# A change to a kernel

A Trainium2 kernel in raw Bass. Each change is traced through the code before it is run; then its result is given, and at the end why.

## The inputs

From the reference program:

~~~python
D_MODEL = 1024
BATCH = 1
SEQ = 512
DEPTH = 1
DEC_BATCH = 1
DEC_SEQ = 512
PAST_LEN = 128
RET_HEADS = 4
RET_DK = 128
RET_DV = 256
RET_CHUNK = 128
ATT_GROUPS = ((128, 1), (512, 4), (2048, 16))
ATT_HEADS_PER_GROUP = 8
ATT_HEADS = ATT_HEADS_PER_GROUP * len(ATT_GROUPS)
ATT_DH = 64
N_EXPERTS = 16
EC_CAPACITY_FACTOR = 2
EXPERT_HIDDEN = 2048
ROPE_THETA = 10000.0
EPS = 1e-6
N_BRANCHES = 2
RQ = RET_HEADS * RET_DK
RV = RET_HEADS * RET_DV
AQ = ATT_HEADS * ATT_DH
A_OUT = ATT_HEADS_PER_GROUP * ATT_DH
IN_COLS = 2 * RQ + 2 * RV + 3 * AQ + N_BRANCHES * D_MODEL
kernel_name = "hybrid_retention_dilated_attn_ec_moe_encoder"
_drawn_inputs = setup_inputs
def setup_inputs(seed: int = 0) -> dict:
    key = jax.random.key(seed)
    ks = jax.random.split(key, 20)
    f32 = jnp.float32
    def nrm(k, shape, scale):
        return jax.random.normal(k, shape, f32) * scale
    base_decay = jnp.log(1.0 - 2.0 ** (-5.0 - jnp.arange(RET_HEADS, dtype=f32)))
    return {
        "x_prompt": nrm(ks[0], (BATCH, SEQ, D_MODEL), 1.0),
        "x_sample": nrm(ks[1], (DEC_BATCH, DEC_SEQ, D_MODEL), 1.0),
        "norm_mix": 1.0 + nrm(ks[2], (DEPTH, D_MODEL), 0.02),
        "w_in": nrm(ks[3], (DEPTH, D_MODEL, IN_COLS), D_MODEL ** -0.5),
        "ret_log_decay_fwd": base_decay[None] * jnp.exp(nrm(ks[4], (DEPTH, RET_HEADS), 0.1)),
        "ret_log_decay_bwd": base_decay[None] * jnp.exp(nrm(ks[5], (DEPTH, RET_HEADS), 0.1)),
        "ret_norm": 1.0 + nrm(ks[6], (DEPTH, RV), 0.02),
        "w_ret_out": nrm(ks[7], (DEPTH, RV, D_MODEL), RV ** -0.5),
        "w_att_out": nrm(ks[8], (DEPTH, A_OUT, D_MODEL), A_OUT ** -0.5),
        "w_out": nrm(ks[9], (DEPTH, D_MODEL, D_MODEL), D_MODEL ** -0.5),
        "norm_ffn": 1.0 + nrm(ks[10], (DEPTH, D_MODEL), 0.02),
        "w_router": nrm(ks[11], (DEPTH, D_MODEL, N_EXPERTS), D_MODEL ** -0.5),
        "w_exp_gate": nrm(ks[12], (DEPTH, N_EXPERTS, D_MODEL, EXPERT_HIDDEN), D_MODEL ** -0.5),
        "w_exp_up": nrm(ks[13], (DEPTH, N_EXPERTS, D_MODEL, EXPERT_HIDDEN), D_MODEL ** -0.5),
        "w_exp_down": nrm(ks[14], (DEPTH, N_EXPERTS, EXPERT_HIDDEN, D_MODEL), EXPERT_HIDDEN ** -0.5),
        "norm_final": 1.0 + nrm(ks[15], (D_MODEL,), 0.02),
    }
def setup_inputs(seed=0):
    import zlib
    import numpy as np
    out = dict(_drawn_inputs(seed))
    spreads = {}
    factors = {'norm_mix': 3.18, 'ret_norm': 4.974, 'norm_ffn': 3.349, 'norm_final': 2.857}
    for name, (base, spread) in spreads.items():
        noise = np.random.default_rng([zlib.crc32(name.encode()), seed]).standard_normal(out[name].shape)
        drawn = base * np.exp(spread * noise) if base else spread * noise
        out[name] = __import__('jax').numpy.asarray(drawn.astype(out[name].dtype))
    for name, factor in factors.items():
        out[name] = (out[name] * factor).astype(out[name].dtype)
    return out
~~~

## The kernel

This version passes the check below. Parts that the changes do not touch are left out, as marked.

~~~python
from contextlib import ExitStack, contextmanager
import numpy as np
import concourse.bass as bass
from concourse import mybir
F32 = mybir.dt.float32
F32R = mybir.dt.float32r
BF16 = mybir.dt.bfloat16
F16 = mybir.dt.float16
U32 = mybir.dt.uint32
ALU = mybir.AluOpType
ACT = mybir.ActivationFunctionType
AXX = mybir.AxisListType.X
P = 128
D = 1024
KC = D // P
T = 512
NB = 2
NT = T // P
RH, RDK, RDV = 4, 128, 256
NG, HG, DH = 3, 8, 64
HP = HG // 2
# ... lines 22 to 26 left out
MASKED = -1.0e30
NA, NBC, NC = 256, 384, 256
COLS = NC // P
UNIT = KC * NBC
# ... lines 31 to 36 left out
PER_BATCH = {"proj": 120, "mix": 8, "lo": 12}
# ... lines 38 to 43 left out
NORM2_PLACE = (0, 3, 1, 2)
WARM_START, WARM_FIRST, WARM_GATHER, WARM_SPLIT, WARM_NORM = 3, 1, 6, 2, 4
# ... lines 46 to 51 left out
START = 1
class Tally:
    def __init__(self, slots=1):
        self.slots, self.items, self.laps, self.k = slots, 0, 0, 0
# ... lines 56 to 64 left out
def rolled(eng, count, tallies, per):
    with eng.Fori(0, count) as i:
        kept = {}
        for name, t in tallies.items():
            step = per.get(name, 0)
# ... lines 70 to 97 left out
def attention_schedule(tail):
    extra = {0: (("T", 3),), 1: (("U", 3),), 2: (("V",), ("G",)), 3: (("K", 0), ("K", 1)),
             4: (("K", 2), ("K", 3)), 5: (("O", 0), ("O", 1)), 6: (("O", 2), ("O", 3)),
             9: (("A", 0),), 10: (("A", 1),)} if tail else {}
    out, behind = [], []
    for n in range(NG * NT):
        g, i = divmod(n, NT)
        out.append(("P", g, i))
        if i < len(PIECES):
            out.append(("W", i))
# ... lines 108 to 110 left out
        behind.append(("R", g, i))
    return out
def opening_schedule(follows):
    words = attention_schedule(False)
# ... lines 115 to 124 stand in the diff
              (2, 0): (("B", 3),)}
    for word in words[words.index(("P", 1, 0)):]:
        first.append(word)
        if word[0] == "R":
            first.extend(behind.pop(word[1:], ()) if word[1] > 0 else ())
    return first
def closing_schedule(last):
    ahead = () if last else (("X", 0), ("X", 1), ("X", 2), ("X", 3), ("F", 0), ("F", 1), ("F", 2))
    out = []
# ... lines 134 to 143 stand in the diff
EARLY = 6
def column_schedule(first):
    if first:
        return [("C", 0, 0), ("T", 3), ("C", 0, 1), ("U", 3), ("C", 1, 0), ("V",), ("G",), ("C", 1, 1),
                ("K", 0), ("K", 1), ("C", 3, 0), ("K", 2), ("K", 3), ("C", 3, 1),
                ("O", 0), ("O", 1), ("O", 2), ("O", 3), ("c", 2, 0), ("A", 0), ("A", 1), ("c", 2, 1),
                ("C", 2, 0), ("C", 2, 1)]
    return [("C", u, cc) for u in COLUMN_UNITS for cc in range(COLS)]
def hybrid_encoder(nc, x, w_a, w_b, w_c, w_ca, w_d, w_router, gain_c, gain_rows, decays, norm_final,
                   w_gate, w_up, w_down, ident_c, rope_r_c, rope_a_c, mask0_c, mask12_c, dist_c,
                   normed, y, out):
    ctx = ExitStack()
    with ctx:
        base = 16512
        cursor = [base]
        def put(name, shape, dt, at=None):
            size = int(np.prod(shape[1:])) * {F32: 4, F32R: 4, U32: 4, BF16: 2, F16: 2}[dt]
            size = -(-size // 32) * 32
            place = cursor[0] if at is None else at
            if at is None:
                cursor[0] += size
            return nc.alloc_sbuf_tensor_at(name, shape, dt, offset=place), place, size
        ident, _, _ = put("ident", [P, P], F32)
# ... lines 167 to 179 left out
        ms = small[:, 4:8]
# ... lines 181 to 189 left out
        x_rstd = small[:, 60:64]
# ... lines 191 to 195 left out
        half_ms = small[:, 16:20]
        half_bias = small[:, 28:32]
        eps = small[:, 42:43]
        row_ms = small[:, 60:61]
        row_inv = small[:, 61:62]
        h_hi, h_at, _ = put("h_hi", [P, KC, T], F32R)
# ... lines 202 to 204 left out
        att_t, att_at, _ = put("att_t", [P, HP, T], F32)
        xr, _, _ = put("xr", [P, NT, D], F32, at=h_at)
        q_lo, _, _ = put("q_lo", [P, T], F32R, at=att_at + 4 * T * (HP - 1))
        gain_row, _, _ = put("gain_row", [P, D], F32, at=att_at)
        gain_ffn, _, _ = put("gain_ffn", [P, D], F32, at=att_at + 4 * D)
        w_at = cursor[0]
# ... lines 211 to 213 left out
        slots = 4 * UNIT
        d_hi, d_lo = (put(n, [P, 2 * UNIT], F32R, at=w_at + at * slots)[0] for n, at in (("d_hi", 2), ("d_lo", 4)))
        last_hi, last_lo = (put(n, [P, KC * NC], F32R, at=h_at + 4 * KC * T + at * 4 * KC * NC)[0]
# ... lines 217 to 224 stand in the diff
        area = cursor[0]
        qk_t = [put(f"qk_t{g}", [P, 2, T], F32 if g else F32R)[0] for g in range(NG)]
        v_a = [put(f"v_a{g}", [P, RES, P], F32)[0] for g in range(NG)]
# ... lines 228 to 230 left out
        rqk_lo, _, _ = put("rqk_lo", [P, 2, T], F32R, at=ret_at + 4 * T * (KC - 2))
# ... lines 232 to 237 left out
        sd, _, sd_size = put("sd", [P, NT, T], F32, at=prob_at + 8192)
# ... lines 239 to 243 left out
        r_hi, _, _ = put("r_hi", [P, KC, T], F32R)
# ... lines 245 to 249 left out
        norm2, _, _ = put("norm2", [P, NT, D], F32)
        xr2, _, _ = put("xr2", [P, NT, D], F32)
# ... lines 252 to 303 left out
        bank = [ctx.enter_context(nc.psum_tensor(f"bank{i}", [P, 2, 512], F32)) for i in range(4)]
        ps_proj, ps_tr, ps_sc, ps_out = bank
# ... lines 306 to 309 left out
        s_ident = sem("identity_loaded")
# ... lines 311 to 324 left out
        s_proj_free = [sem(f"projection_read{i}") for i in range(2)]
# ... lines 326 to 339 left out
        s_ms = sem("mean_square_ready")
        s_bias = sem("half_mean_square_scaled")
        s_std = sem("deviation_ready")
# ... lines 343 to 415 left out
        def all_read(eng, frees, t, but=0):
            done = Tally(2)
            done.items, done.laps, done.k = t.items, t.laps, t.k - but
            eng.wait_ge(frees[0], START + done.lap + done.slot)
            eng.wait_ge(frees[1], START + done.lap)
        def natural(i):
            return slice(i * P, (i + 1) * P)
        def head_rows(a):
            return slice(DH * a, DH * (a + 1))
# ... lines 425 to 427 left out
        def tile_read(eng, proj):
            eng.wait_ge(s_proj_free[proj.slot], START + proj.lap + 1)
        def all_stored(eng, count):
            for each in (*s_store_x, *s_store_n):
                eng.wait_ge(each, 16 * count)
        def thirds(a, groups):
            return a.rearrange("p (g h d) -> p g h d", g=groups, h=2)
        x_res = x.rearrange("b i p d -> b (i p) d").rearrange("b (q r) d -> b r q d", r=RES)
        y_res, normed_res = (a.rearrange("(b q r) d -> b r q d", b=NB, r=RES) for a in (y, normed))
# ... lines 437 to 443 stand in the diff
                sp.wait_ge(s_wlo[w.slot], START + w.lap)
                sp.dma_start(w_raw[w.slot][:, 0:size], src).then_inc(s_wraw[w.slot], 16)
                w.k += 1
            def load_retention(h):
                load_unit(w_a[h, 0], KC * NA)
                for part in range(2):
                    sp.wait_ge(s_wlo[w.slot], START + w.lap)
                    half = KC // 2 * NA
                    sp.dma_start(w_raw[w.slot][:, 0:2 * half].rearrange("p (u n) -> p u n", u=2),
# ... lines 453 to 458 left out
            def load_tokens(b, tiles):
                for i in tiles:
                    sp.dma_start(xt[:, i, :], x_res[b, i]).then_inc(s_x[i], 16)
            def load_first_unit(part):
                if part == 0:
                    sp.wait_ge(s_wlo[w.slot], START + w.lap)
                lo, hi = OPENING[part]
                last = part == len(OPENING) - 1
                sp.dma_start(w_raw[w.slot][:, NBC * lo:NBC * hi], w_b[0, 0][:, NBC * lo:NBC * hi])\
                    .then_inc(s_wraw[w.slot] if last else s_wpart[part], 16)
# ... lines 469 to 474 stand in the diff
                load_first_unit(0)
                load_first_unit(1)
# ... lines 477 to 479 left out
                if b == 0:
                    load_tokens(0, range(2, NT))
                    sp.dma_start(rope_a[:, :, :, :], rope_a_c).then_inc(s_angles, 16)
                load_unit(w_b[0, 1], KC * NBC)
                if b == 0:
                    for dst, src in ((rope_r[:, :, :, :], rope_r_c), (mask0[:, :], mask0_c),
                                     (mask12[:, :], mask12_c), (dist[:, :, :], dist_c), (gain[:, :], gain_c),
                                     (decay_all[:, :, :], decays), (router[:, :, :], w_router)):
                        sp.dma_start(dst, src).then_inc(s_tables, 16)
# ... lines 489 to 500 left out
                sp.wait_ge(s_proj, done + GATES_DONE)
                apart(sp, s_apart_sp)
                for i in range(NT):
                    sp.dma_start(xr[:, i, :], x_res[b, i]).then_inc(s_xr[i], 16)
                sp.wait_ge(s_proj, done + ATT_OUT_DONE)
                apart(sp, s_apart_sp)
                sp.dma_start(gain_ffn[:, :], gain_rows[1]).then_inc(s_gain2, 16)
                if b < NB - 1:
                    sp.dma_start(gain_row[:, :], gain_rows[0]).then_inc(s_gain, 16)
                load_unit(w_d[2], KC * NC)
                load_unit(w_d[3], KC * NC)
                if b < NB - 1:
                    sp.wait_ge(s_proj, done + COLUMNS_DONE)
                    apart(sp, s_apart_sp)
                    load_tokens(b + 1, range(NT))
            sp.wait_ge(s_proj, START + NB * PER_BATCH["proj"])
            sp.dma_start(final_gain[:, :], norm_final).then_inc(s_final_gain, 16)
            mt = {"raw": Tally(RAW_SLOTS), "unit": Tally()}
            def load_expert_unit(src):
                raw, unit = mt["raw"], mt["unit"]
                if unit.k >= RAW_SLOTS:
                    if unit.k == RAW_SLOTS:
                        sp.wait_ge(s_gather, 16)
                    sp.wait_ge(s_mlo, unit.n(1 - RAW_SLOTS))
# ... lines 525 to 549 left out
            sp.wait_ge(s_added, 16 * (NE - 1))
            for i in range(NB * NT):
                sp.dma_start(y_tile[i][:, :], y[P * i:P * (i + 1), :]).then_inc(s_y[i], 16)
            for i in range(NB * NT):
                sp.wait_ge(s_yout, i + 1)
                sp.dma_start(out[i // NT, i % NT], y_tile[i][:, :]).then_inc(s_stored[i % 2], 16)
            sp.wait_ge(s_rows_stored, 16)
        @block.gpsimd
        def _(pool):
            for each in primed:
                pool.sem_inc(each, START)
# ... lines 561 to 567 left out
            def split_piece(size, part):
                lo, hi = PIECES[part]
                cols = slice(size // 8 * lo, size // 8 * hi)
# ... lines 571 to 594 left out
            def seam_step(what, arg, b):
                if what == "D":
# ... lines 597 to 600 left out
                    if half == 1:
                        tile_read(pool, proj)
                        apart(pool, s_apart_pool)
                        pool.dma_start(y_res[b, i], xr2[:, i, :]).then_inc(s_store_x[i], 16)
# ... lines 605 to 609 left out
                elif what == "M":
# ... lines 611 to 613 left out
                    pool.dma_start(normed_res[b, i], norm2[:, NORM2_PLACE[i], :]).then_inc(s_store_n[i], 16)
# ... lines 615 to 678 left out
            for each in s_stored:
                pool.wait_ge(each, 16 * NB * NT // 2)
# ... lines 681 to 689 left out
        def _(pe):
            t = some("w", "proj", "tr", "sc", "out", "rope", "ret", "step", "half", "turned")
            w, proj, tr, sc, outs = t["w"], t["proj"], t["tr"], t["sc"], t["out"]
            def project_values(part, i):
                tile = Tally(2)
                tile.items, tile.laps, tile.k = proj.items, proj.laps, proj.k + (i if part == 0 else 0)
                wh, wl = (a[w.slot][:, 0:KC * NA].rearrange("p (u c n) -> p c u n", u=2, n=NA) for a in (w_hi, w_lo))
                if part == 0 and i < 2:
                    pe.wait_ge(s_proj_free[tile.slot], START + tile.lap)
# ... lines 699 to 701 left out
                sums = (ps_proj[:, tile.slot, :], ps_out[:, tile.slot, :])[i // 2]
# ... lines 703 to 712 left out
            def project(cols, chunks, hi, lo, tokens, opening=None, begin=0, end=None):
                sl = w.slot
                wh = w_hi[sl][:, 0:chunks * cols].rearrange("p (c n) -> p c n", c=chunks)
                wl = w_lo[sl][:, 0:chunks * cols].rearrange("p (c n) -> p c n", c=chunks)
                if begin == 0:
                    pe.wait_ge(s_proj_free[proj.slot], START + proj.lap)
                for c in range(begin, end or chunks):
                    for k, (at, _) in enumerate(OPENING):
                        if opening is not None and c == at and k < len(OPENING) - 1:
                            pe.wait_ge(s_fpiece[k], opening + 1)
                        elif opening is not None and c == at:
                            unit_ready()
                    for n, (a, v) in enumerate(((hi, wh), (hi, wl), (lo, wh))):
                        last = pe.matmul(ps_proj[:, proj.slot, 0:cols], a[:, c, tokens], v[:, c, :],
                                         start=c == n == 0, stop=c == chunks - 1 and n == 2)
                if end is None:
                    last.then_inc(s_proj, 1)
# ... lines 730 to 750 stand in the diff
                tile = Tally(2)
                tile.items, tile.laps, tile.k = proj.items, proj.laps, proj.k + later
                sl = w.slot
                wh = w_hi[sl][:, 0:chunks * NC].rearrange("p (c n) -> p c n", c=chunks)
                wl = w_lo[sl][:, 0:chunks * NC].rearrange("p (c n) -> p c n", c=chunks)
                if begin == 0:
                    pe.wait_ge(s_proj_free[tile.slot], START + tile.lap)
                for c in range(begin, end or chunks):
                    if halves and c == 0:
                        pe.wait_ge(s_half, t["half"].n(1))
                        t["half"].k += 1
                    if halves and c == chunks // 2:
                        unit_ready()
                    if ready is not None and c in ready:
                        pe.wait_ge(s_lo, ready[c])
                    for n, (v, a) in enumerate(((wh, hi), (wl, hi), (wh, lo))):
                        last = pe.matmul(ps_proj[:, tile.slot, :], v[:, c, natural(cc)], a[:, c, :],
                                         start=c == n == 0, stop=c == chunks - 1 and n == 2)
                if end is None:
                    last.then_inc(s_proj, 1)
                    proj.k += 1
# ... lines 772 to 782 left out
            def attention_step(what, arg):
                step = t["step"]
# ... lines 785 to 825 left out
                elif what == "T":
                    for a in range(2):
                        pe.wait_ge(s_prob, step.n(1))
# ... lines 829 to 949 left out
            pe.wait_ge(s_ident, 16)
            for b in range(NB):
# ... lines 952 to 958 left out
                def column(first):
                    los = START + b * PER_BATCH["lo"]
                    for what, *arg in column_schedule(first):
# ... lines 962 to 965 left out
                        elif what in "cC":
                            u, cc = arg
                            if cc == 0 and u != 2:
                                unit_ready()
                            if u < 2:
                                project_turned(KC, h_hi, h_lo, cc)
# ... lines 972 to 978 stand in the diff
                            else:
                                project_turned(KC, r_hi, r_lo, cc, halves=cc == 0)
                            if what == "C" and cc == COLS - 1:
# ... lines 982 to 987 left out
            all_read(pe, s_proj_free, proj)
            for k, times in enumerate(WARM_ROUNDS.values()):
                pe.wait_ge(s_round, k + 1)
                keep_busy(times, ps_proj[:, 0, :])
            for a in (chosen_at, chosen):
                pe.wait_ge(s_best, 1)
                pe.wait_ge(s_tr_free[tr.slot], START + tr.lap)
                pe.transpose(ps_tr[0:CAP, tr.slot, 0:48], a[0:48, :], ident[0:48, 0:48]).then_inc(s_tr, 1)
# ... lines 996 to 999 left out
            unit, slot, mtr, step = mt.values()
            def use(ps, hi, lo, chunk, first, last):
                pe.wait_ge(s_mlo, unit.n(1))
                wh, wl = m_hi[slot.slot], m_lo[slot.slot]
# ... lines 1004 to 1013 left out
            def gate_cols(first=False):
                if step.k > 0:
                    pe.wait_ge(s_sg, step.n())
# ... lines 1017 to 1020 left out
            def up_cols():
                if step.k > 0:
                    pe.wait_ge(s_hid, step.n())
# ... lines 1024 to 1074 left out
        def _(act):
# ... lines 1076 to 1078 left out
            def split_unit(size, part=None):
                lo, hi = (0, 8) if part is None else part if part in HALVES else PIECES[part]
                cols = slice(size // 8 * lo, size // 8 * hi)
# ... lines 1082 to 1087 left out
            def split_out(n):
                act.wait_ge(s_wraw[w.slot], w.lap * 16 + 16)
                act.wait_ge(s_proj, START + began[0])
                act.activation(out_hi[n], shaped(w_raw[w.slot], n), ACT.Copy).then_inc(s_whi, 1)
                w.k += 1
            def operand_hi(dst, src, scale=1.0):
                act.activation(dst, src, ACT.Copy, scale=scale).then_inc(s_hi, 1)
                t["hi"].k += 1
            def projected(dst, src):
                act.wait_ge(s_proj, START + proj.n(1))
                act.activation(dst, src, ACT.Copy).then_inc(s_proj_free[proj.slot], 1)
            def stored(b, norms, mixed):
                for i in norms:
                    act.wait_ge(s_store_n[i], 16 * b)
                if mixed:
                    for each in s_store_x:
                        act.wait_ge(each, 16 * b)
            def attention_step(what, arg, tail, opening=0):
# ... lines 1106 to 1125 left out
                elif what == "D":
                    sc.k += 2
                    for a in range(2):
                        act.wait_ge(s_sm, START + score.n(1))
                        act.activation(prob[a][:, :], prob[a][:, :], ACT.Exp, bias=shift[:, a:a + 1],
                                       scale=DH ** -0.5, accum_out=psum_row[:, a:a + 1]).then_inc(s_exp, 1)
# ... lines 1132 to 1150 left out
            def retention_step(what, arg):
# ... lines 1152 to 1159 left out
                elif what == "O":
                    i = arg[0]
                    act.wait_ge(s_gated, ret.n() * NT + (i + 1))
                    act.activation(ps_out[:, outs.slot, 0:RDV], ps_out[:, outs.slot, 0:RDV], ACT.Square,
                                   accum_out=ret_ms[:, i:i + 1]).then_inc(s_out_free[outs.slot], 1)
                    outs.k += 1
                    if i == NT - 1:
                        act.wait_ge(s_rvar, ret.n(1))
                        act.activation(ret_rstd, ret_inv, ACT.Sqrt).then_inc(s_rrstd, 1)
# ... lines 1169 to 1172 left out
            scratch = norm2[:, NORM2_PLACE[NT - 1], :]
            def seam_step(what, arg, b):
                i = arg[-1]
                if what == "X":
                    act.wait_ge(s_x[i], 16 * (b + 2))
                    if b >= 0:
                        act.wait_ge(s_ms, 2 * b * NT + i + 1)
                    act.activation(scratch, xt[:, i, :], ACT.Square, accum_out=x_ms[:, i:i + 1]).then_inc(s_xms, 1)
                    act.wait_ge(s_eps, 1)
                    act.wait_ge(s_xms, (b + 1) * NT + i + 1)
                    act.activation(x_ms[:, i:i + 1], x_ms[:, i:i + 1], ACT.Sqrt, bias=eps, scale=1.0 / D)\
                        .then_inc(s_xstd, 1)
                elif what == "D":
# ... lines 1186 to 1204 stand in the diff
                        act.wait_ge(s_wpart[i], 16 * (b + 2))
                    else:
                        act.wait_ge(s_wraw[w.slot], w.lap * 16 + 16)
# ... lines 1208 to 1212 left out
                elif what == "H":
                    if i == 0:
                        all_read(act, s_proj_free, proj)
                    for half in range(2):
                        act.wait_ge(s_tr, tr.n(1))
                        operand_hi(h_hi[:, 4 * half:4 * half + 4, natural(i)],
                                   ps_tr[:, tr.slot, :].rearrange("p (c n) -> p c n", c=4))
                        tr.k += 1
                elif what == "N":
# ... lines 1222 to 1227 left out
                elif what == "E":
                    act.wait_ge(s_max, b * NT + i + 1)
                    act.activation(aff[:, i, :], logits[i], ACT.Exp, bias=soft[:, i:i + 1],
                                   accum_out=soft_sum[:, i:i + 1]).then_inc(s_raff, 1)
                elif what == "B":
                    tr.k += 1
# ... lines 1234 to 1240 stand in the diff
                        if arg[0] == len(PIECES) - 1:
                            sizes.pop(0)
                    elif what == "P":
# ... lines 1244 to 1246 left out
                        if kind == "head" and (u, i) == (2, 0):
                            act.wait_ge(s_first_half, t["first"].n(1))
                            t["first"].k += 1
                        if kind != "head":
# ... lines 1251 to 1253 left out
                            if kind == "open" and b > 0 and i == 0:
# ... lines 1255 to 1262 left out
                        else:
                            if i == 0:
                                act.wait_ge(s_tr, tr.n())
                            sums = (ps_proj, ps_out)[i // 2][:, proj.slot, :]
# ... lines 1267 to 1274 left out
            act.activation(x_rstd[:, 0:1], eps, ACT.Sqrt).then_inc(s_warm, 1)
            for b in range(NB):
# ... lines 1277 to 1337 left out
                def next_column(n, last=None):
                    for what, u, cc in column_schedule(False):
# ... lines 1340 to 1343 left out
                        if u < 2:
                            act.wait_ge(s_proj, START + proj.n(1))
                            act.activation(gates[:, u, cc, :], ps_proj[:, proj.slot, :], ACT.Sigmoid)\
                                .then_inc(s_proj_free[proj.slot], 1)
# ... lines 1348 to 1359 left out
            raw, slot, unit, done, mtr, step = mt.values()
# ... lines 1361 to 1369 left out
            def swish_step():
                act.wait_ge(s_used, done.n())
                if step.k > 0:
                    act.wait_ge(s_hid, step.n())
# ... lines 1374 to 1413 left out
            def result_roots(i):
                act.wait_ge(s_yvar, i // 2 + 1)
                act.activation(y_ms[:, i:i + 2], y_inv[:, i:i + 2], ACT.Sqrt).then_inc(s_yrstd, 1)
            def last_expert():
# ... lines 1418 to 1447 left out
                act.activation(scaled[:, :], hid[:, :], ACT.Square, accum_out=row_ms).then_inc(s_rowsq, 1)
                act.wait_ge(s_rowvar, 1)
                act.activation(row_ms, row_inv, ACT.Sqrt).then_inc(s_rowrstd, 1)
# ... lines 1451 to 1463 left out
        def _(dve):
# ... lines 1465 to 1471 left out
            def split_unit(size, part=None):
                lo, hi = (0, 8) if part is None else part if part in HALVES else PIECES[part]
                cols = slice(size // 8 * lo, size // 8 * hi)
# ... lines 1475 to 1483 left out
            def split_out(n):
                dve.wait_ge(s_whi, t["piece"].n(1))
                dve.tensor_tensor(out_lo[n], shaped(w_raw[w.slot], n), out_hi[n].bitcast(F32), ALU.subtract)\
                    .then_inc(s_wlo[w.slot], 1)
                t["piece"].k += 1
                w.k += 1
# ... lines 1490 to 1506 left out
            def scale_step(a):
                dve.wait_ge(s_exp, t["step"].n(1))
# ... lines 1509 to 1512 left out
            def retention_lo(c):
                operand_lo(r_lo[:, c, :], ret_t[:, c, :], r_hi[:, c, :], gain[:, c:c + 1]).then_inc(s_lo, 1)
                t["lo"].k += 1
            def attention_step(what, arg, att_head):
                score = t["score"]
                if what == "R" and arg[0] is None:
                    turned, at = t["turned"], natural(arg[1])
                    dve.wait_ge(s_turned_hi, turned.n(1))
                    dve.tensor_tensor(rqk_lo[:, :, at],
                                      ps_out[:, turned.slot, 0:2 * P].rearrange("p (a n) -> p a n", a=2),
                                      rqk_hi[:, :, at].bitcast(F32), ALU.subtract).then_inc(s_turned_lo, 1)
                    turned.k += 1
                elif what == "R":
                    if arg[0] == 0:
                        dve.wait_ge(s_pair_hi, t["pair"].n(1))
                        for k, lo in ((0, q_lo), (1, k_lo)):
                            at = natural(arg[1])
                            last = dve.tensor_tensor(lo[:, at], ps_tr[:, tr.slot, natural(k)],
# ... lines 1531 to 1581 left out
            def retention_step(what, arg, ret_head):
# ... lines 1583 to 1589 left out
                elif what == "K":
# ... lines 1591 to 1594 left out
                    at = P * (NT - 1 - j)
# ... lines 1596 to 1623 left out
            def seam_step(what, arg, b):
                i = arg[-1]
                if what == "X":
# ... lines 1627 to 1630 left out
                    then(dve.reciprocal(x_rstd[:, i:i + 1], x_ms[:, i:i + 1]))
                    dve.scalar_tensor_tensor(xt[:, i, :], xt[:, i, :], x_rstd[:, i:i + 1], gain_row[:, :],
                                             ALU.mult, ALU.mult).then_inc(s_xn, 1)
# ... lines 1634 to 1641 stand in the diff
                        dve.wait_ge(s_ms, 2 * b * NT + i + 1)
                        dve.tensor_scalar(half_bias[:, i:i + 1], half_ms[:, i:i + 1], 1.0 / D, EPS,
                                          ALU.mult, ALU.add).then_inc(s_bias, 1)
                    dve.wait_ge(s_proj, START + proj.n(1))
# ... lines 1646 to 1651 stand in the diff
                    last = i == len(OPENING) - 1
                    dve.wait_ge(s_whi, t["piece"].n())
                    dve.tensor_tensor(w_lo[w.slot][:, cols], w_raw[w.slot][:, cols],
                                      w_hi[w.slot][:, cols].bitcast(F32), ALU.subtract)\
# ... lines 1656 to 1658 left out
                elif what == "H":
                    for half in range(2):
                        dve.wait_ge(s_tr, tr.n(1))
                        blk = (slice(None), slice(4 * half, 4 * half + 4), natural(i))
# ... lines 1663 to 1665 left out
                elif what == "M":
                    if i == 0:
                        dve.wait_ge(s_gain2, 16 * (b + 1))
                    dve.wait_ge(s_std, b * NT + i + 1)
                    then(dve.reciprocal(rstd[:, i:i + 1], ms[:, i:i + 1]))
                    for half in range(2):
                        cols = slice(T * half, T * (half + 1))
                        dve.scalar_tensor_tensor(norm2[:, NORM2_PLACE[i], cols], xr2[:, i, cols], rstd[:, i:i + 1],
                                                 gain_ffn[:, cols], ALU.mult, ALU.mult).then_inc(s_n2, 1)
# ... lines 1675 to 1684 left out
                elif what == "E":
# ... lines 1686 to 1695 left out
                            ps_tr[0:NE, tr.slot, 64 * half:64 * half + 64])
                    last.then_inc(s_tr_free[tr.slot], 1)
                    tr.k += 1
# ... lines 1699 to 1705 stand in the diff
                        if arg[0] == len(PIECES) - 1:
                            w.k += 1
                    elif what == "W":
# ... lines 1709 to 1711 left out
                    elif what == "P" and kind == "head":
                        if arg[0] == 0:
                            rotate(rope_r, arg[1], 2)
                            dve.wait_ge(s_rope_x, t["turn"].n())
                            dve.sem_inc(s_proj_free[proj.slot], 1)
# ... lines 1717 to 1736 left out
            dve.memset(eps, EPS).then_inc(s_eps, 1)
            a, bb = KC * NA, KC * NBC
            for b in range(NB):
# ... lines 1740 to 1746 left out
                def gated(u, cc):
                    dve.wait_ge(s_proj, START + proj.n(1))
                    dve.wait_ge(s_proj_free[proj.slot], START + proj.lap)
                    g = gates[:, 1 if u == 3 else 0, cc, :]
                    dve.tensor_tensor(g, ps_proj[:, proj.slot, :], g, ALU.mult)\
                        .then_inc(s_proj_free[proj.slot], 1)
# ... lines 1753 to 1757 left out
                def mixed_los(first):
                    for cc in range(COLS):
                        operand_lo(mixed_lo[:, bass.ds(first + cc, 1), :], gates[:, 0, cc:cc + 1, :],
                                   mixed_hi[:, bass.ds(first + cc, 1), :]).then_inc(s_mixed, 1)
# ... lines 1762 to 1764 left out
                def first_column():
                    for what, *arg in column_schedule(True):
                        if what == "C":
                            u, cc = arg
                            if u < 2:
                                proj.k += 1
                                if cc == 0:
                                    split_unit((HP if u == 1 else KC) * NC)
                            elif u == 3:
                                if cc == 0:
                                    dve.wait_ge(s_gate, b + 1)
                                else:
# ... lines 1777 to 1789 stand in the diff
                            if what == "U":
                                attention_lo(0)
                                attention_lo(1)
                        else:
                            retention_step(what, arg, RH - 1)
# ... lines 1795 to 1803 stand in the diff
                                    retention_lo(c)
                    mixed_los(0)
                def next_column(n, last=None):
                    for what, u, cc in column_schedule(False):
# ... lines 1808 to 1811 left out
                        elif (u, cc) == (2, 0):
# ... lines 1813 to 1815 left out
                            else:
                                split_out(0)
# ... lines 1818 to 1863 left out
            raw, slot, unit, done, mtr, step = mt.values()
# ... lines 1865 to 1872 left out
            def hidden_step():
                dve.wait_ge(s_used, done.n())
                dve.wait_ge(s_sg, step.n(1))
# ... lines 1876 to 1980 left out
def masks():
# ... lines 1982 to 1984 left out
    first = np.where(near, 0.0, MASKED).reshape(P, 7 * P)
# ... lines 1986 to 1993 left out
def units(w):
    n, rows, cols = w.shape
    return np.ascontiguousarray(w.reshape(n, rows // P, P, cols).transpose(0, 2, 1, 3).reshape(n, P, -1))
def kernel(**inputs):
# ... lines 1998 to 2005 left out
    def cols(m, at, n):
# ... lines 2007 to 2046 left out
~~~

## The check

Each version is built for the chip and then run in the instruction-level simulator with its race detector on. The run must end, and the outputs must be finite and agree with the reference within bounds. A version can fail by a data race, a semaphore race, a deadlock, NaN or inf, wrong values, a read of memory that it has not written, or a refusal by the build. The simulator fills memory that was never written with NaN and refuses most reads of bytes that still belong to an earlier tile. The race detector takes semaphore waits and drains, with what follows from them, as order. Queue order serves between TensorE's matmuls and transposes, except in the row-tile case below; on another engine it does not order a compute instruction's write after an earlier compute instruction's read, whatever the distance. It also counts as data races, when nothing orders them, two engines on one PSUM bank and 32-partition quadrant, reads included; two matmuls from different row tiles of one tiling mode into one bank and quadrant; and two Pool instructions in which different Q7 cores both read or both write the same 16 partitions, the cores being counted from each operand's start partition. A wait on an engine's compute instruction covers its earlier compute instructions. Most reads of SBUF or PSUM bytes last written under another tensor's name are refused, padding included.

## Change 1, to the kernel above

~~~diff
--- before.py
+++ after.py
@@ -115,10 +115,10 @@
     if not follows:
         first = [("Z", WARM_START), ("X", 0), ("F", 0), ("H", 0), ("Z", WARM_FIRST), ("F", 1), ("Q", 0, 0),
                  ("X", 1), ("F", 2), ("H", 1),
-                 ("X", 2), ("P", 0, 0), ("X", 3), ("Q", 0, 1), ("H", 2), ("W", 0), ("P", 0, 1), ("R", 0, 0),
+                 ("X", 2), ("X", 3), ("P", 0, 0), ("Q", 0, 1), ("H", 2), ("W", 0), ("P", 0, 1), ("R", 0, 0),
                  ("Q", 0, 2), ("H", 3), ("W", 1), ("P", 0, 2), ("R", 0, 1), ("W", 2), ("P", 0, 3), ("R", 0, 2)]
         return first + words[words.index(("P", 1, 0)):]
-    first = [("H", 0), ("L", 1), ("Q", 0, 0), ("M", 3), ("H", 1), ("P", 0, 0), ("W", 0), ("N", 2),
+    first = [("H", 0), ("Y", 3), ("L", 1), ("Q", 0, 0), ("M", 3), ("H", 1), ("P", 0, 0), ("W", 0), ("N", 2),
              ("Q", 0, 1), ("L", 2), ("H", 2), ("P", 0, 1), ("N", 3), ("Q", 0, 2), ("R", 0, 0), ("W", 1),
              ("L", 3), ("H", 3), ("P", 0, 2), ("W", 2), ("R", 0, 1), ("E", 0), ("E", 1), ("P", 0, 3), ("R", 0, 2)]
     behind = {(1, 0): (("E", 2), ("E", 3)), (1, 1): (("B", 0),), (1, 2): (("B", 1),), (1, 3): (("B", 2),),
@@ -134,10 +134,10 @@
     for i in range(NT):
         out.append(("D", 0, i))
         out.extend(ahead[i:i + 1])
-    out += [("D", 1, 0), *ahead[NT:NT + 1], ("M", 0), ("D", 1, 1), *ahead[NT + 1:], ("N", 0), ("M", 1), ("D", 1, 2), ("L", 0), ("N", 1), ("M", 2),
-            ("D", 1, 3)]
+    out += [("D", 1, 0), ("Y", 0), *ahead[NT:NT + 1], ("M", 0), ("D", 1, 1), ("Y", 1), *ahead[NT + 1:], ("N", 0),
+            ("M", 1), ("D", 1, 2), ("Y", 2), ("L", 0), ("N", 1), ("M", 2), ("D", 1, 3)]
     if last:
-        out += [("L", 1), ("N", 2), ("z", WARM_NORM), ("M", 3), ("L", 2), ("E", 0), ("E", 1), ("E", 2), ("N", 3),
+        out += [("Y", 3), ("L", 1), ("N", 2), ("z", WARM_NORM), ("M", 3), ("L", 2), ("E", 0), ("E", 1), ("E", 2), ("N", 3),
                 ("z", WARM_NORM), ("B", 0), ("B", 1), ("L", 3), ("B", 2), ("E", 3), ("B", 3)]
     return out
 COLUMN_UNITS = (0, 1, 3, 2)
@@ -217,8 +217,11 @@
                             for n, at in (("last_hi", 0), ("last_lo", 1)))
         half_unit = KC * NC // 2
         out_hi, out_lo = ([a[:, 0:2 * half_unit], a[:, :].rearrange("p (k n) -> p k n", n=half_unit)[:, 2:6:3, :],
-                           a[:, 3 * half_unit:5 * half_unit], b[:, :]]
+                           b[:, :], a[:, 3 * half_unit:5 * half_unit]]
                           for a, b in ((d_hi, last_hi), (d_lo, last_lo)))
+        far = [(w_at + k * slots - h_at - 4 * KC * T) // (4 * NC) - at * KC + 12 for at, k in ((0, 2), (1, 4))]
+        pair_hi, pair_lo = (put(n, [P, far[at] + KC, NC], F32R, at=h_at + 4 * KC * T + at * 4 * KC * NC)[0]
+                            for at, n in ((0, "pair_hi"), (1, "pair_lo")))
         norm2_t, _, _ = put("norm2_t", [P, KC, P], F32, at=att_at)
         xt, _, _ = put("xt", [P, NT, D], F32, at=ret_at)
         r_lo, _, _ = put("r_lo", [P, KC, T], F32R, at=ret_at)
@@ -437,7 +440,6 @@
         block = ctx.enter_context(nc.Block())
         @block.sync
         def _(sp):
-            sp.dma_start(ident[:, :], ident_c).then_inc(s_ident, 16)
             t = {"w": Tally(2)}
             w = t["w"]
             def load_unit(src, size):
@@ -469,6 +471,7 @@
                 if last:
                     w.k += 1
             load_tokens(0, range(1))
+            sp.dma_start(ident[:, :], ident_c).then_inc(s_ident, 16)
             sp.dma_start(gain_row[:, :], gain_rows[0]).then_inc(s_gain, 16)
             for b in range(NB):
                 done = START + b * PER_BATCH["proj"]
@@ -730,21 +733,18 @@
                     proj.k += 1
             def project_out(half, i, mixed):
                 pe.wait_ge(s_proj_free[proj.slot], START + proj.lap)
-                blocks = [a[:, :].rearrange("p (k n) -> p k n", n=NC) for a in (d_hi, d_lo, last_hi, last_lo)]
+                blocks = [a[:, :].rearrange("p (k n) -> p k n", n=NC) for a in (d_hi, d_lo)]
                 for c in range(KC):
                     if half == i == 0:
                         pe.wait_ge(s_mixed, mixed + c + 1)
                     if half == 0:
                         step = 8 if c < KC // 2 else 16
-                        wh, wl = ([a[:, c:c + step + 1:step, :]] for a in blocks[0:2])
+                        wh, wl = (a[:, c:c + step + 1:step, :] for a in blocks)
                     else:
-                        wh, wl = ([blocks[k][:, 12 + c, :], blocks[k + 2][:, c, :]] for k in range(2))
+                        wh, wl = (a[:, c:c + far[k] + 1:far[k], :] for k, a in enumerate((pair_hi, pair_lo)))
                     for n, (a, v) in enumerate(((mixed_hi, wh), (mixed_hi, wl), (mixed_lo, wh))):
-                        for u, each in enumerate(v):
-                            last = pe.matmul(ps_proj[:, proj.slot, 0:2 * NC] if half == 0 else
-                                             ps_proj[:, proj.slot, NC * u:NC * (u + 1)], a[:, c, natural(i)], each,
-                                             start=c == n == u == 0,
-                                             stop=c == KC - 1 and n == 2 and u == len(v) - 1)
+                        last = pe.matmul(ps_proj[:, proj.slot, :], a[:, c, natural(i)], v,
+                                         start=c == n == 0, stop=c == KC - 1 and n == 2)
                 last.then_inc(s_proj, 1)
                 proj.k += 1
             def project_turned(chunks, hi, lo, cc, ready=None, halves=False, begin=0, end=None, later=0):
@@ -972,7 +972,8 @@
                             elif u == 3:
                                 project_turned(HP, a_hi, a_lo, cc, {0: los + HP} if first else None)
                             elif what == "c":
-                                project_turned(KC, r_hi, r_lo, cc, {0: los + HP + EARLY}, cc == 0, 0, EARLY, cc)
+                                project_turned(KC, r_hi, r_lo, cc, {c: los + HP + c + 1 for c in range(EARLY)},
+                                               cc == 0, 0, EARLY, cc)
                             elif first:
                                 project_turned(KC, r_hi, r_lo, cc,
                                                {c: los + HP + c + 1 for c in range(EARLY, KC)}, begin=EARLY)
@@ -1186,19 +1187,23 @@
                     half = arg[0]
                     if i == 0:
                         began[0] = proj.n()
+                    if half == i == 0:
+                        act.activation(x_rstd[:, 0:1], eps, ACT.Sqrt)
                     if half == 0 and i < 2:
                         split_out(2 + i)
-                    tile_read(act, proj)
-                    cols = slice(T * half, T * (half + 1))
-                    sums = half_ms if half == 0 else ms
-                    act.activation(norm2[:, NORM2_PLACE[i], cols], xr2[:, i, cols], ACT.Square,
-                                   accum_out=sums[:, i:i + 1]).then_inc(s_ms, 1)
+                    if half == 0:
+                        tile_read(act, proj)
+                        act.activation(norm2[:, NORM2_PLACE[i], 0:T], xr2[:, i, 0:T], ACT.Square,
+                                       accum_out=half_ms[:, i:i + 1]).then_inc(s_ms, 1)
                     proj.k += 1
-                    if half == 1:
-                        act.wait_ge(s_bias, b * NT + i + 1)
-                        act.wait_ge(s_ms, (2 * b + 1) * NT + i + 1)
-                        act.activation(ms[:, i:i + 1], ms[:, i:i + 1], ACT.Sqrt, bias=half_bias[:, i:i + 1],
-                                       scale=1.0 / D).then_inc(s_std, 1)
+                elif what == "Y":
+                    all_read(act, s_proj_free, proj)
+                    act.activation(norm2[:, NORM2_PLACE[i], T:2 * T], xr2[:, i, T:2 * T], ACT.Square,
+                                   accum_out=ms[:, i:i + 1]).then_inc(s_ms, 1)
+                    act.wait_ge(s_bias, b * NT + i + 1)
+                    act.wait_ge(s_ms, (2 * b + 1) * NT + i + 1)
+                    act.activation(ms[:, i:i + 1], ms[:, i:i + 1], ACT.Sqrt, bias=half_bias[:, i:i + 1],
+                                   scale=1.0 / D).then_inc(s_std, 1)
                 elif what == "F":
                     lo, hi = OPENING[i]
                     if i < len(OPENING) - 1:
@@ -1234,7 +1239,7 @@
             def run(schedule, kind, sizes, tail=False, b=None):
                 sizes = list(sizes)
                 for what, *arg in schedule:
-                    if what in "XFHMNLEB" and kind == "open":
+                    if what in "XFHYMNLEB" and kind == "open":
                         seam_step(what, arg, b - 1)
                     elif what == "W":
                         split_unit(sizes[0], arg[0])
@@ -1634,8 +1639,6 @@
                 elif what == "D":
                     half = arg[0]
                     cols = slice(T * half, T * (half + 1))
-                    if half == 0 and i < 2:
-                        split_out(2 + i)
                     if half == 0:
                         dve.wait_ge(s_xr[i], 16 * (b + 1))
                     else:
@@ -1646,6 +1649,8 @@
                     dve.tensor_tensor(xr2[:, i, cols], ps_proj[:, proj.slot, :], xr[:, i, cols], ALU.add)\
                         .then_inc(s_proj_free[proj.slot], 1)
                     proj.k += 1
+                    if half == 0 and i < 2:
+                        split_out(2 + i)
                 elif what == "F":
                     t["piece"].k += 1
                     cols = slice(NBC * OPENING[i][0], NBC * OPENING[i][1])
@@ -1699,7 +1704,7 @@
             def run(schedule, kind, sizes, att_head, ret_head, b=None):
                 sizes = list(sizes) if sizes else None
                 for what, *arg in schedule:
-                    if what in "XFHMNLEB" and kind == "open":
+                    if what in "XFHYMNLEB" and kind == "open":
                         seam_step(what, arg, b - 1)
                     elif what == "W" and kind == "head":
                         t["piece"].k += 1
@@ -1777,13 +1782,10 @@
                                     for half in HALVES:
                                         split_unit(KC * NC, half)
                                 gated(u, cc)
-                                if cc == 1:
-                                    retention_lo(0)
-                                    retention_lo(1)
                             else:
                                 gated(u, cc)
                         elif what == "c":
-                            if arg == [2, 0]:
+                            if arg == [2, 1]:
                                 split_unit(KC * NC)
                         elif what in "TUV":
                             attention_step(what, arg, HP - 1)
@@ -1795,9 +1797,9 @@
                             if what == "G":
                                 attention_lo(2)
                                 attention_lo(3)
-                            if what == "O" and arg[0] < 2:
-                                retention_lo(2 * arg[0] + 2)
-                                retention_lo(2 * arg[0] + 3)
+                            if what == "O" and arg[0] < EARLY // 2:
+                                retention_lo(2 * arg[0])
+                                retention_lo(2 * arg[0] + 1)
                             if what == "A" and arg[0] == 1:
                                 all_read(dve, s_tr_free, tr)
                                 for c in range(EARLY, KC):
~~~

### Trace

1. The hunks in order.
- `opening_schedule`: `("X", 3)` goes ahead of `("P", 0, 0)`; the following opening gains `("Y", 3)`.
- `closing_schedule`: `Y` words follow each `("D", 1, i)`.
- Allocation: entries 2 and 3 of `out_hi`/`out_lo` trade places. New tensors `pair_hi` and `pair_lo` are placed over existing bytes, with block distances `far`.
- `sp`: the `ident` load follows the first token load; `s_ident` still receives 16.
- `project_out`: each product becomes one 512-column matmul. Half 0 reads `d_hi`/`d_lo`, half 1 reads `pair_hi`/`pair_lo`, into `ps_proj`.
- PE `c` word: `s_lo` is awaited chunk by chunk.
- ACT `D`/`Y`: the second square and the root move to `Y`; one extra `Sqrt` writes `x_rstd[:, 0:1]`.
- Both `run` filters learn `Y`.
- DVE: `split_out` follows the add, one `split_unit` moves to `[2, 1]`, and `retention_lo` moves to `O` 0 to 2.

2. Opening order and `ident`. `pe.wait_ge(s_ident, 16)` still covers the load, wherever it sits on SP. `X` 3 before `P` 0 0 needs only `s_x[3]`, fed by `load_tokens(0, range(2, NT))`, which depends on the `w_b` pieces and not on `P` in the printed lines. The left-out lines 477 to 479 lie between and are not guessed at. No fault is printed here.

3. `Y` counts. For b=0, `D` half 0 raises `s_ms` to 1..4. `Y` i then raises it to 5..8, and waits for `(2*0+1)*4+i+1` = 5..8. For b=1 the values are 9..12 and 13..16. The DVE bias step waits for `2*b*NT+i+1`, which is 1..4 or 9..12 and is met by half 0. `s_bias` is raised in DVE's half-1 `D` before its add, and `Y` waits for `b*NT+i+1`. Does the square read `xr2[:, i, T:2*T]` too early? After `D` 1 i, `all_read` with both slots covers every add counted so far. In the following opening `Y` 3 comes before `Q`, so `proj` still stands after the eighth `D`. Closed by `all_read(act, s_proj_free, proj)`.

4. The new `Sqrt` into `x_rstd[:, 0:1]`. The next DVE writer is the reciprocal in `X` 0, downstream of `s_xstd`, which ACT raises after this instruction. The last DVE reader is the token scaling of the preceding seam, long before; PE's projections from those tokens, and ACT's waits on them, follow it. `eps` was written under `s_eps`. Both operands are legal SBUF columns for ACT.

5. Column words. DVE `O` 0 gives chunks 0 and 1, `O` 1 gives 2 and 3, and `O` 2 gives 4 and 5, since `EARLY // 2` is 3. `s_lo` then passes `los+4+1` up to `los+4+6`. PE's `c` 2 0 waits for exactly those values, c=0 through 5, with the same order of increments. Chunks 6 and 7 still follow `A` 1, which respects `rqk_lo` lying over chunks 6 and 7 of `r_lo`. The moved `split_unit` belongs to a later unit than the one split in halves at `C` 3 1, so PE's `c` 2 0 and `c` 2 1 do not wait for it. This closes.

6. Order of the split units. `half_unit` is 8*256/2 = 1024 elements, four blocks of 256. Unit 0 fills blocks 0..7 of `d_hi`; unit 1 fills 8..11 and 20..23. Half 0 reads c and c+8 for c=0..3, then c and c+16 for c=4..7, giving 20..23. That matches, and two blocks of 256 fill one 512-column bank. Now unit 2 fills `last_hi` (8 blocks), and unit 3 fills `d_hi` blocks 12..19. Half 1 wants unit 2 in columns 0..255 and unit 3 in 256..511. The pair view starts at `last_hi`, so block c is unit 2. Block c+far is at byte `w_at + 2*slots + (12+c)*1024`, which is `d_hi` block 12+c, so the numeric positions match. For `pair_lo` the `- at * KC` term removes the 8192-byte later start; k=4 matches `d_lo`. The addresses depend on an exact floor division; the allocations between are partly left out.

7. Who writes the bytes of `pair_hi` under that name? `put` calls `nc.alloc_sbuf_tensor_at(name, ...)`, so `pair_hi` is a tensor of its own, distinct from `last_hi` and `d_hi`. ACT writes with `act.activation(out_hi[n], shaped(w_raw[w.slot], n), ACT.Copy)`. `out_hi[2]` is `b[:, :]` with b=`last_hi`; `out_hi[3]` is a slice of `d_hi`. DVE writes `out_lo[n]`, which is `last_lo` and `d_lo`. Neither list contains a pair tensor. The list is built before the pair tensors exist, and the diff adds no write to them.

8. Who reads them? `wh, wl = (a[:, c:c + far[k] + 1:far[k], :] for k, a in enumerate((pair_hi, pair_lo)))` feeds `pe.matmul`. First trip, half 1, i=0, c=0, n=0: the moving operand is `pair_hi` blocks 0 and `far[0]`. Block 0 was last written as `last_hi`, block `far[0]` as `d_hi`. A middle trip, c=4, and the last, c=7 with `pair_lo`, have the same mismatch. The former code read `d_hi`, `d_lo`, `last_hi` and `last_lo` under the names that wrote them. The check refuses most reads of bytes last written under another tensor's name. No semaphore or equal address cures that.

9. Is the first half-1 trip reached? Half 0 needs units 0 and 1. Afterwards ACT's `split_out(2)` and `split_out(3)` wait for `s_proj` at `START + began`, reached by the first half-0 tile. DVE now adds first and then subtracts, and its add needs only that tile and `s_xr`. No cycle appears, so PE arrives at the pair read in batch 0.

10. Weighing. Timing, counts and value order hold in the printed lines. The certain fault on every schedule is the half-1 weight read through `pair_hi`, whose bytes belong to `last_hi` and `d_hi`. The forecast is a refused read in the simulator at the first `project_out` of half 1.

Verdict before the run: it reads memory that it has not written, or goes out of bounds (chance of passing: 5 in 100).

### Result

The version read memory that it had not written, or went out of bounds.

~~~text
RuntimeError: Attempt to read data for sbuf tensor pair_hi_80 (id: 37) accessed memory that's potentially conflicting with
  - d_hi_76 (line 165, 
~~~

## Trying a fix

Steps 7 and 8 found this fault: the message, cut after `d_hi_76 (line 165,`, names `pair_hi_80` as reader and `d_hi_76` as owner. A repair must write units 2 and 3 under the pair names; `out_hi` and `out_lo` supply both engines and keep the single matmul.

~~~diff
--- before.py
+++ after.py
@@ -217,10 +217,10 @@
                             for n, at in (("last_hi", 0), ("last_lo", 1)))
         half_unit = KC * NC // 2
+        far = [(w_at + k * slots - h_at - 4 * KC * T) // (4 * NC) - at * KC + 12 for at, k in ((0, 2), (1, 4))]
+        pair_hi, pair_lo = (put(n, [P, (far[at] + KC) * NC], F32R, at=h_at + 4 * KC * T + at * 4 * KC * NC)[0]
+                            for at, n in ((0, "pair_hi"), (1, "pair_lo")))
         out_hi, out_lo = ([a[:, 0:2 * half_unit], a[:, :].rearrange("p (k n) -> p k n", n=half_unit)[:, 2:6:3, :],
-                           b[:, :], a[:, 3 * half_unit:5 * half_unit]]
-                          for a, b in ((d_hi, last_hi), (d_lo, last_lo)))
-        far = [(w_at + k * slots - h_at - 4 * KC * T) // (4 * NC) - at * KC + 12 for at, k in ((0, 2), (1, 4))]
-        pair_hi, pair_lo = (put(n, [P, far[at] + KC, NC], F32R, at=h_at + 4 * KC * T + at * 4 * KC * NC)[0]
-                            for at, n in ((0, "pair_hi"), (1, "pair_lo")))
+                           b[:, 0:KC * NC], b[:, m * NC:(m + KC) * NC]]
+                          for a, b, m in ((d_hi, pair_hi, far[0]), (d_lo, pair_lo, far[1])))
         norm2_t, _, _ = put("norm2_t", [P, KC, P], F32, at=att_at)
         xt, _, _ = put("xt", [P, NT, D], F32, at=ret_at)
@@ -742,5 +742,6 @@
                         wh, wl = (a[:, c:c + step + 1:step, :] for a in blocks)
                     else:
-                        wh, wl = (a[:, c:c + far[k] + 1:far[k], :] for k, a in enumerate((pair_hi, pair_lo)))
+                        wh, wl = (a[:, :].rearrange("p (k n) -> p k n", n=NC)[:, c:c + m + 1:m, :]
+                                  for a, m in ((pair_hi, far[0]), (pair_lo, far[1])))
                     for n, (a, v) in enumerate(((mixed_hi, wh), (mixed_hi, wl), (mixed_lo, wh))):
                         last = pe.matmul(ps_proj[:, proj.slot, :], a[:, c, natural(i)], v,
~~~

Both blocks of each half-1 operand are now written under the name that reads them, and each entry stays a flat run of 2048 elements for `shaped`. Half 0 reads only `d_hi` and `d_lo` blocks 0 to 11 and 20 to 23, so the pair writes to 12 to 19 take no owner from it. Risks are an inexact `far`, which would overlap block 11, and later words that the first stop hid; a pass is likelier. Chance of passing: 77 in 100.

The patched version passed the check.

The pass confirms that the check accepts the pair names for both the writes and the half-1 reads. If `far` is exact, the patch only quiets the check: addresses, waits and the single matmul stay as they were. Nothing is given up; `last_hi` and `last_lo` lose their printed use. "Must" in the try is too strong: the two matmuls of the former code, each under the name that wrote its weights, also satisfy the rule. "Each entry" is false: entry 1, `[:, 2:6:3, :]`, is two runs of 1024. It was not run on a chip.

## Why change 1 failed

The rule is the check's: most reads of bytes last written under another tensor's name are refused, and this matmul operand's read is one of them. Before the change the two 256-column matmuls of half 1 each kept to one tensor, so no operand crossed names.

On a chip (not run) likely only the checker objects. Names do not exist there, and the first half-1 tile waits for a `s_proj_free` increment that DVE issues after both `split_out` calls. This holds if the floor division in `far` is exact; the allocations that settle it are left out.

The trace in hindsight. Steps 7 and 8 decided it.

Step 9 is likely false in "reached by the first half-0 tile". `began[0] = proj.n()` is taken before that tile, and other code waits for the next tile with `proj.n(1)`, so the value is one lower and earlier tiles meet it; `Tally.n` is left out. Step 9 also omits that, in the printed lines, half 1 gets its weights ordered only through `s_proj_free`.

Step 5 on the moved `split_unit` and step 4 on `s_xstd` lean on left-out lines. The patched version keeps those edits, and its pass settles both for the simulator.

To carry over. When a change reads bytes through a tensor placed over others, check that the last write of those bytes before the read goes under the name that reads them; equal addresses and sound waits do not satisfy this checker.
